# A change to a kernel

A Trainium2 kernel in raw Bass. Each change is traced through the code before it is run; then its result is given, and at the end why.

## The inputs

From the reference program:

~~~python
D_MODEL = 1024
BATCH = 1
SEQ = 512
DEPTH = 1
N_MIXERS = 2
N_HYENA_LAYERS = (DEPTH + N_MIXERS - 1) // N_MIXERS
N_NA_LAYERS = DEPTH // N_MIXERS
GRID_W = 64
RMS_EPS = 1e-6
HY_SHORT_CONV = 3
HY_EMB_DIM = 33
HY_N_BANDS = (HY_EMB_DIM - 1) // 2
HY_FILTER_WIDTH = 64
HY_FAST_DECAY_PCT = 0.3
HY_SLOW_DECAY_PCT = 1.5
HY_DECAY_TARGET = 1e-2
NA_HEADS = 16
NA_HEAD_DIM = D_MODEL // NA_HEADS
NA_KH = 8
NA_KW = 16
FFN_HIDDEN = -(-8 * D_MODEL // (3 * 256)) * 256
DEPTH_2 = 2
CHUNK = 64
N_MEM = 256
A_GROUPS = 4
A_GROUP_DIM = 128
A_WIDTH = A_GROUPS * A_GROUP_DIM
A_BLOCK = 128
FOX_HEADS = 8
FOX_HEAD_DIM = 64
FOX_WIDTH = FOX_HEADS * FOX_HEAD_DIM
Q_BLOCK = 128
POOL_WINDOWS = (2, 4, 8, 16)
POOL_GROUP_DIM = 128
POOL_WIDTH = len(POOL_WINDOWS) * POOL_GROUP_DIM
CONV_WIDTH = 512
CONV_K = 3
MIX_WIDTH = 1024
EVEN_IN = 2 * A_WIDTH + 3 * FOX_WIDTH + FOX_HEADS
ODD_IN = POOL_WIDTH + 3 * CONV_WIDTH
XA_HEADS = 4
XA_HEAD_DIM = 128
XA_WIDTH = XA_HEADS * XA_HEAD_DIM
def setup_inputs(seed=0):
    out = dict(first_inputs(seed))
    for name, value in second_inputs(seed + 1).items():
        if name != "x":
            out[name + "_2"] = value
    return out
def setup_inputs(seed=0):
    import zlib
    import numpy as np
    out = dict(_drawn_inputs(seed))
    spreads = {}
    factors = {'norm_ffn': 2.74,
     'hy_f_b1': 8.0,
     'hy_f_b2': 8.0,
     'hy_f_b3': 8.0,
     'hy_f_freq': 8.0,
     'g_xa_2': 8.0,
     'g_mem_2': 5.503,
     'xa_gq_2': 8.0,
     'xa_gk_2': 8.0,
     'e_g_qn_2': 6.017,
     'e_g_kn_2': 5.236,
     'o_s_pool_2': 2.932}
    for name, (base, spread) in spreads.items():
        noise = np.random.default_rng([zlib.crc32(name.encode()), seed]).standard_normal(out[name].shape)
        drawn = base * np.exp(spread * noise) if base else spread * noise
        out[name] = __import__('jax').numpy.asarray(drawn.astype(out[name].dtype))
    for name, factor in factors.items():
        out[name] = (out[name] * factor).astype(out[name].dtype)
    return out
~~~

## The kernel

This version passes the check below. Parts that the changes do not touch are left out, as marked.

~~~python
import math
from contextlib import ExitStack, contextmanager
import numpy as np
import concourse.bass as bass
from concourse import mybir
P = 128
T = 512
D = 1024
KT = D // P
TT = T // P
FF = -(-(8 * D) // (3 * 256)) * 256
FT = FF // P
# ... lines 13 to 15 left out
BLK_HALVES = (slice(0, HALF_BLK), slice(HALF_BLK, BLK))
EPS = 1e-6
NEG = -1e30
HEADS, HD = 8, 64
# ... lines 20 to 25 left out
HALF = D // 2
# ... lines 27 to 119 left out
def build(nc, ins, out):
# ... lines 121 to 160 left out
    def par(name, k=0, rows=P):
# ... lines 162 to 182 left out
    e_hi = put("e_hi", [P, TT, HALF], F32R)
    e_lo = put("e_lo", [P, TT, HALF], F32R)
    o_hi = put("o_hi", [P, TT, HALF], F32R)
    o_lo = put("o_lo", [P, TT, HALF], F32R)
    zpad_at = pos[0]
    s_hi = put("s_hi", [P, TT, HALF], F32R)
    s_lo = put("s_lo", [P, TT, HALF], F32R)
# ... lines 190 to 194 left out
    odd_part = late_h("odd_part", [P, 2, HALF])
    prod = late_h("prod", [P, 2, HALF])
    g_pm = at("g_pm", [P, 2, 2, 2, HALF], offset=tmp_at)
# ... lines 198 to 210 left out
    s_hi = [s_hi, at("s_hi1", [P, TT, HALF], F32R, offset=x_at)]
    s_lo = [s_lo, at("s_lo1", [P, TT, HALF], F32R, offset=x_at + 4 * TT * HALF)]
    x_again = at("x_again", [P, TT, D], offset=zpad_at)
    y_hi, y_lo, y_raw = [], [], []
    e_hi, e_lo, o_hi, o_lo = [[first, at(f"{name}1", [P, TT, HALF], F32R, offset=a_at + 4 * TT * HALF * i)]
                              for i, (name, first) in enumerate((("e_hi", e_hi), ("e_lo", e_lo), ("o_hi", o_hi), ("o_lo", o_lo)))]
    for half, start in enumerate((eo_at, a_at)):
# ... lines 218 to 262 left out
    def turned(pt, p, qt, j=None):
        t, qs = pt[qt // 2][p % len(pt[qt // 2])], slice(qt % 2 * P, (qt % 2 + 1) * P)
# ... lines 265 to 301 left out
    acc = ctx.enter_context(nc.psum_tensor("acc", [P, 4, 512], F32))
    aux = ctx.enter_context(nc.psum_tensor("aux", [P, 4, 512], F32))
    def sem(name):
        return ctx.enter_context(nc.semaphore(name))
# ... lines 306 to 310 left out
    acc_ready = sem("acc_ready")
    acc_free = sem("acc_free")
    aux_ready = sem("aux_ready")
    aux_free = sem("aux_free")
# ... lines 315 to 336 left out
    in_x_again = sem("in_x_again")
# ... lines 338 to 366 left out
    def half_inputs(eng, half):
        ch = slice(half * HALF, (half + 1) * HALF)
# ... lines 369 to 375 left out
    def _(pe):
        lo_seen, acc_freed, aux_freed = Count(w_lo_ready), Count(acc_free), Count(aux_free)
# ... lines 378 to 383 left out
        def open_acc(name=None):
            acc_mark[name] = n_acc[0]
            if n_acc[0] >= 4:
                pe.wait_ge(acc_free, acc_freed.next())
            n_acc[0] += 1
            return acc[:, (n_acc[0] - 1) % 4, :]
        def open_aux(name=None):
            if n_aux[0] >= 4:
                pe.wait_ge(aux_free, aux_freed.next())
            mark[name] = n_aux[0]
            n_aux[0] += 1
            return aux[:, (n_aux[0] - 1) % 4, :]
        def aux_result(name):
            pe.wait_ge(aux_free, mark[name] + 1)
# ... lines 398 to 405 left out
        def exact(o, l_hi, l_lo, r_hi, r_lo, start, stop):
            nc.tensor.matmul(o, l_hi, r_hi, start=start, stop=False)
            nc.tensor.matmul(o, l_hi, r_lo, start=False, stop=False)
            return nc.tensor.matmul(o, l_lo, r_hi, start=False, stop=stop)
        def acc_result(name):
            pe.wait_ge(acc_free, acc_mark[name] + 1)
        def wide_block(r_hi, r_lo, kt=KT, outs=2, between=None, wait_from=KT, n=T, rows=P, name=None,
                       inside=None, each=None, low_from=KT):
            wh, wl = block_in(kt, rows * outs, whole=kt * rows * outs <= HALF_BLK)
            for o in range(outs):
                bank = open_acc((name, o))
                for k in range(kt):
# ... lines 418 to 427 left out
                    cs = slice(o * rows, (o + 1) * rows)
                    last = exact(bank[0:rows, 0:n], wh[:, k, cs], wl[:, k, cs], r_hi[:, k, 0:n], r_lo[:, k, 0:n],
                                 k == 0, k == kt - 1)
                last.then_inc(acc_ready, 1)
# ... lines 432 to 434 left out
        def token_blocks(l_hi, l_lo, tiles, name=None, between=None, inside=None, at=None):
            banks = []
            for b in range(2):
                wh, wl = block_in(4, 512)
                for t in range(tiles):
                    if (b, t) == at:
                        inside()
                    if b == 0:
                        banks.append(open_acc((name, t)))
                    for k in range(4):
                        if t == 0 and k == 2:
                            second_half()
                        ts = slice(t * P, (t + 1) * P)
                        last = exact(banks[t], l_hi[:, 4 * b + k, ts], l_lo[:, 4 * b + k, ts], wh[:, k, :], wl[:, k, :],
                                     b == 0 and k == 0, b == 1 and k == 3)
                    if b == 1:
                        last.then_inc(acc_ready, 1)
# ... lines 452 to 456 left out
        def stats(sums=sumsq, wait=True):
            if wait:
                pe.wait_ge(acc_free, n_acc[0] - 2)
            bank = open_aux("stats")
            nc.tensor.matmul(bank, ones[:, :], sums[:, :], start=True, stop=True).then_inc(aux_ready, 1)
        def stats_columns(*sums):
            bank = open_aux("stats_columns")
# ... lines 464 to 467 left out
            last.then_inc(aux_ready, 1)
        def transposes(name, parts, in_acc=False):
            bank = open_acc(name) if in_acc else open_aux(name)
# ... lines 471 to 473 left out
            last.then_inc(acc_ready if in_acc else aux_ready, 1)
        def plain(name, l, r, rows=P, n=T):
            bank = open_aux(name)
            nc.tensor.matmul(bank[0:rows, 0:n], l, r, start=True, stop=True).then_inc(aux_ready, 1)
        def out_projection(r_hi, r_lo, ready=0, after_first=None, low_from=KT):
            for j in range(4):
                wide_block(r_hi, r_lo, wait_from=ready if j == 0 else KT, low_from=low_from if j == 0 else KT)
# ... lines 481 to 487 left out
        def layer(j):
            if j:
                pe.wait_ge(sine_ready, j)
            plain(("layer", j), (fw1, fw2, fw3)[j][:, :], (hbuf if j else feat)[:, :], rows=64)
        pe.wait_ge(in_ident, 16)
        pe.wait_ge(in_gain, 16)
        transposes("gain", [row_a[0:8, :]])
        def x_transposes(k):
            if k % 2 == 0:
                pe.wait_ge(in_x[k // 2], 16)
            transposes(("x", k), [x_tok[:, t, k * P:(k + 1) * P] for t in range(TT)])
        def parameters():
            pe.wait_ge(in_const, 16)
            pe.wait_ge(in_param, 16 * (len(PARAM_A) - 1 + len(PARAM_B) + len(PARAM_64)))
            transposes("param", [row_a[:, :], row_b[0:NCOL - P, :]])
            pe.wait_ge(in_filter, 16 * 4)
            layer(0)
        for k in range(3):
            x_transposes(k)
        def taps(half, n):
            if n == 0:
                pe.wait_ge(sine_ready, 3)
                pe.wait_ge(in_half[half], 48)
            last_taps = (half, n) == (1, TT - 1)
            for r in range(2):
                bank = open_aux(("taps", half, n, r))
                if last_taps and r:
                    for j in range(2):
                        open_aux(("spare", j))
                nc.tensor.matmul(bank, h3[:, n * P:(n + 1) * P], f_wout[:, r, :], start=True, stop=True)\
                    .then_inc(aux_ready, 3 if last_taps and r else 1)
        def x_stats():
            parameters()
            aux_result(("x", KT - 1))
            stats(wait=False)
        for b in range(12):
            between = {0: x_stats, 1: lambda: layer(1)}.get(b)
            each = (lambda k: x_transposes(k + 3) if k + 3 < KT else None) if b == 0 else None
            if b - 1 in TAPS_AFTER:
                between = lambda b=b: taps(*TAPS_AFTER[b - 1])
            wide_block(a_hi, a_lo, between=between, wait_from=0 if b == 0 else KT, each=each)
            if b == 2:
                layer(2)
        def signal(half, in_acc):
            for t in range(TT):
                par, j = t // 2, t % 2
                transposes(("s", half, t), [s_t[:, 4 * half + ct, 256 * j:256 * (j + 1)]
                                            .rearrange("c (n two) -> c two n", two=2)[:, par, :] for ct in range(4)],
                           in_acc=in_acc)
        def tap_norms():
            pe.wait_ge(tap_sum, 2 * TT)
            for j in range(3):
                open_aux(("no norm", j))
            bank = open_aux("norms")
            for h, sums in enumerate((sumsq, sq)):
                for ct in range(4):
# ... lines 544 to 565 stand in the diff
                pe.wait_ge(y_lo_ready, 2 * (2 * half + j + 1))
                for ct in range(4):
                    cs = slice(ct * P, (ct + 1) * P)
                    for odd in range(2):
                        ns = slice(256 * odd, 256 * (odd + 1))
                        for t in (j, 2 + j):
                            last = exact(banks[ct][:, ns], y_hi[half][:, 4 * odd + t, cs], y_lo[half][:, 4 * odd + t, cs],
                                         inv_hi[:, t, ns], inv_lo[:, t, ns], t == 0 and not odd, t == 3 and odd == 1)
                    if j == 1:
                        last.then_inc(acc_ready if in_acc else aux_ready, 1)
        pe.wait_ge(acc_free, 12)
# ... lines 577 to 583 stand in the diff
        forward("S", 0, 0, False, middle=lambda: signal(1, True))
        forward("G", 0, 1, True)
        forward("S", 0, 1, True)
        pe.wait_ge(eo_ready, 3 * TT)
        pe.wait_ge(late_eo_ready, TT)
        forward("G", 1, 0, False)
        acc_result(("s", 1, TT - 1))
        forward("S", 1, 0, False)
        forward("G", 1, 1, True)
        forward("S", 1, 1, True)
        block_done(24)
        pe.wait_ge(in_x_again, 16)
        for k in range(KT):
            transposes(("x again", k), [x_again[:, t, k * P:(k + 1) * P] for t in range(TT)])
        inv_hi, inv_lo = block_in(4, T, whole=True)
        inverse(0, False)
        inverse(1, True)
        block_done(4)
        operand(4)
        out_projection(c_hi, c_lo, ready=KT, low_from=4)
        def out_transposes(k, first):
            pe.wait_ge(acc_free, first + k + 1)
            transposes(("out", k), [x[:, k, t * P:(t + 1) * P] for t in range(TT)])
        def swiglu(last=False):
            wide_block(a_hi, a_lo, inside=stats, wait_from=0)
            wide_block(a_hi, a_lo)
            with counted_loop(pe, FT // 2 - 1, {lo_seen: 4, acc_freed: 4}):
                for _ in range(2):
                    wide_block(a_hi, a_lo)
            block_outs.extend([2, 2] * (FT // 2 - 2))
            n_acc[0] += 4 * (FT // 2 - 2)
            h_in, first = [0], n_acc[0]
            for pair in range(4):
                banks = []
                for k0, k1 in DOWN:
                    wh, wl = block_in(k1 - k0, 256)
                    for o in range(2):
                        if k0 == 0:
                            banks.append(open_acc())
                        cs = slice(o * P, (o + 1) * P)
                        for k in range(k0, k1):
                            if h_in[0] == k:
                                operand()
                                h_in[0] += 1
                            if o == 0 and k - k0 == 4:
                                second_half()
                            if last and (pair, o, k) == (3, 1, FT - 3):
                                out_transposes(6, first)
                            mm = exact(banks[o], wh[:, k - k0, cs], wl[:, k - k0, cs], h_hi[:, k, :], h_lo[:, k, :],
                                       k == 0, k == FT - 1)
                        if k1 == FT:
                            mm.then_inc(acc_ready, 1)
                    if k1 != FT:
                        mm.then_inc(w_passed, 1)
                    block_done(2 if k1 == FT else 0)
                    if last and pair and k0 == 0:
# ... lines 640 to 644 left out
        def even_sums():
            pe.wait_ge(acc_free, n_acc[0] - 2)
            stats_columns(sumsq, tmp[4])
        def even_roots():
            operand()
            for first in (40, 44):
                bank = open_aux("roots")
# ... lines 652 to 654 left out
                last.then_inc(aux_ready, 1)
        def gmlp(g):
            bank = open_aux(("gmlp", g))
# ... lines 658 to 660 left out
            last.then_inc(aux_ready, 1)
# ... lines 662 to 672 left out
        bank = open_acc("f")
        open_acc("f spare")
        for k in range(KT):
            last = exact(bank[0:8, :], wh[:, k, :], wl[:, k, :], a_hi[:, k, :], a_lo[:, k, :], k == 0, k == KT - 1)
        last.then_inc(acc_ready, 2)
# ... lines 678 to 688 left out
        def mixed_values(p):
# ... lines 690 to 692 left out
            bank = open_aux(("O", p))
            for i in range(2):
# ... lines 695 to 698 left out
                for kt in range(kts):
                    qs = slice(P if kt == kts - 1 else 0, 2 * P)
                    out_cs = slice(2 * P * i + qs.start, 2 * P * (i + 1))
                    for j in range(2):
                        cs = slice(HD * j, HD * j + P)
                        last = exact(bank[:, out_cs], v_hi[:, kt, p, cs], v_lo[:, kt, p, cs], hi[:, j, kt, qs], lo[:, j, kt, qs],
                                     kt == 0 and j == 0, kt == kts - 1 and j == 1)
            last.then_inc(aux_ready, 1)
        for what, p, qt in FOX_PE:
            n = P * (qt + 1)
            if what == "S":
                banks = [open_acc(("S", p, qt, j)) for j in range(2)]
                scores[0] += 2
                n = max(n, 2 * P)
                for l, r in ((q_hi, k_hi), (q_hi, k_lo), (q_lo, k_hi)):
                    for j in range(2):
                        rows = slice(HD * j, HD * (j + 1))
                        nc.tensor.matmul(banks[j][:, 0:n], l[rows, p, qt * P:(qt + 1) * P], r[rows, p, 0:n],
                                         start=l is q_hi and r is k_hi, stop=False)
                for j in range(2):
                    h, rows = 2 * p + j, slice(HD * j, HD * j + 40)
                    nc.tensor.matmul(banks[j][:, 0:n], sel_r[rows, h:h + 1].to_broadcast([40, P]), decay_r[rows, 0:n],
                                     start=False, stop=False)
                for j in range(2):
                    nc.tensor.matmul(banks[j][:, n - 2 * P:n], ident_r[:, :], mask_r if qt else mask_0,
                                     start=False, stop=True)                        .then_inc(acc_ready, 1)
            elif what == "T":
# ... lines 726 to 735 left out
        banks = [open_acc(("mixed", o)) for o in range(2)]
        for o in range(2):
            cs = slice(o * P, (o + 1) * P)
            for k in range(KT - 1):
# ... lines 740 to 743 left out
                exact(banks[o], wh[:, k, cs], wl[:, k, cs], ye_hi[:, k, :], ye_lo[:, k, :], k == 0, False)
# ... lines 745 to 747 left out
        for o in range(2):
            cs, k = slice(o * P, (o + 1) * P), KT - 1
            exact(banks[o], wh[:, k, cs], wl[:, k, cs], ye_hi[:, k, :], ye_lo[:, k, :], False, True).then_inc(acc_ready, 1)
# ... lines 751 to 754 left out
        def cross(layer):
# ... lines 756 to 759 left out
            def query_columns(first):
                bank = open_aux("query_columns")
# ... lines 762 to 770 left out
                last.then_inc(aux_ready, 1 if first == 0 else 3)
            def scores_of(h, parts=(0, 1)):
                acc_result((("query", layer, h // 2), h % 2))
                for j in parts:
                    bank = open_acc(("cross", layer, h, j))
                    scores[0] += 1
                    for e in range(2):
                        qs = slice((2 * j + e) * P, (2 * j + e + 1) * P)
                        last = exact(bank[:, e * M:(e + 1) * M], xq_hi[:, h, qs], xq_lo[:, h, qs],
                                     xk_hi[:, h, :], xk_lo[:, h, :], True, True)
                    last.then_inc(acc_ready, 1)
# ... lines 782 to 786 left out
            def mix(h):
# ... lines 788 to 790 left out
                hs = slice(h * P, (h + 1) * P)
                bank = open_aux(("mixed", layer, h))
                for m in range(2):
                    last = exact(bank, xv_hi[:, m, hs], xv_lo[:, m, hs], xpt_hi[h % 2][:, m, :], xpt_lo[h % 2][:, m, :],
                                 m == 0, m == 1)
                last.then_inc(aux_ready, 1)
# ... lines 797 to 805 left out
            value_banks = [open_aux(("value", layer, m)) for m in range(2)]
            def values(b):
                wh, wl = block_in(4, 512)
                for m in range(2):
                    ms = slice(m * P, (m + 1) * P)
                    for k in range(4):
                        if m == 0 and k == 2:
                            second_half()
                        last = exact(value_banks[m], m_hi[:, 4 * b + k, ms], m_lo[:, 4 * b + k, ms], wh[:, k, :], wl[:, k, :],
# ... lines 815 to 833 left out
            banks = [open_acc(("crossed", o)) for o in range(4)]
            def crossed(k, outs):
                aux_result(("mixed", layer, k))
                for o in outs:
                    cs = slice(o * P, (o + 1) * P)
                    last = exact(banks[o], wh[:, k, cs], wl[:, k, cs], xo_hi[:, k, :], xo_lo[:, k, :], k == 0, k == 3)
                    if k == 3:
                        last.then_inc(acc_ready, 1)
# ... lines 842 to 869 left out
        swiglu(last=True)
    @block.vector
    def _(dve):
        V = nc.vector
        acc_done, acc_read = Count(acc_ready), Count(acc_free)
        aux_done, aux_read = Count(aux_ready), Count(aux_free)
# ... lines 876 to 896 left out
        def take_acc():
            settle()
            dve.wait_ge(acc_ready, acc_done.next())
            n_acc[0] += 1
            return acc[:, (n_acc[0] - 1) % 4, :]
# ... lines 902 to 905 left out
        def take_aux():
            settle()
            dve.wait_ge(aux_ready, aux_done.next())
            n_aux[0] += 1
            return aux[:, (n_aux[0] - 1) % 4, :]
# ... lines 911 to 935 left out
        def halve(hi, lo, src, last=for_pe):
# ... lines 937 to 948 left out
        def add_square(k, sums, square, last=None):
# ... lines 950 to 957 left out
        def normed_sum(add, next_gain, after_second=None):
            late = []
            for k in range(KT):
# ... lines 961 to 965 left out
                operand_low(k, par(*next_gain(k)))
# ... lines 967 to 973 left out
        for k in range(KT):
            bank, gain = take_aux(), par("norm_mix", k)
# ... lines 976 to 979 left out
        def layer_argument(j):
            h = take_aux()[0:64, :]
            step(V.tensor_scalar(h, h, par("hy_f_b%d" % (j + 1), rows=64), par("hy_f_freq", rows=64), ALU.add, ALU.mult))
# ... lines 983 to 998 left out
        def normed_z(row, e):
            bank, z = take_acc(), zbuf[e]
            V.tensor_scalar(z[:, 0:T + 2:T + 1], par("hy_b_in", row).to_broadcast([P, 2]), -1.0, None, ALU.mult)
            signal_with(V.tensor_tensor(z[:, 1:T + 1], bank, rstd[:, :], ALU.mult), z_formed)
            return bank
        def convolved(part, ct, e, bank):
            z, row = zbuf[e], part * KT + ct
            acted()
            step(V.scalar_tensor_tensor(bank, z[:, 1:T + 1], par("hy_conv_w", 24 + row), bank, ALU.mult, ALU.add))
            dst = (x0[:, ct, :], s_t[:, ct, :], bank)[part]
            ins = V.scalar_tensor_tensor(dst, z[:, 2:T + 2], par("hy_conv_w", 48 + row), bank, ALU.mult, ALU.add)
# ... lines 1010 to 1039 left out
        def take_four(in_acc):
            settle()
            done, count = (acc_done, n_acc) if in_acc else (aux_done, n_aux)
# ... lines 1043 to 1045 left out
            return acc if in_acc else aux
        def free_four(ins, in_acc):
            freed = acc_read if in_acc else aux_read
# ... lines 1049 to 1051 left out
        def signal(half, in_acc):
            banks = take_four(in_acc)
            acted()
            free_four(V.tensor_tensor(s_lo[half][:, :, :], banks[:, :, :], s_hi[half][:, :, :].bitcast(F32), ALU.subtract),
                      in_acc)
        def filter_sums(f, in_acc):
            banks = take_four(in_acc)
            acted()
            V.tensor_tensor(g_pm[:, f, 1, :, :], banks[:, 0:2, :], odd_part[:, :, :], ALU.subtract)
            free_four(V.tensor_tensor(g_pm[:, f, 0, :, :], banks[:, 0:2, :], odd_part[:, :, :], ALU.add), in_acc)
        def both(bank):
            return bank.to_broadcast([P, 2, HALF])
        def signal_sums(in_acc, last=for_act):
            banks = take_four(in_acc)
            acted()
            step(V.tensor_tensor(banks[:, 2:4, :], banks[:, 0:2, :], odd_part[:, :, :], ALU.subtract))
            last(V.tensor_tensor(banks[:, 0:2, :], banks[:, 0:2, :], odd_part[:, :, :], ALU.add))
            settle()
        def sums_elsewhere(in_acc):
            done, freed, count = (acc_done, acc_read, n_acc) if in_acc else (aux_done, aux_read, n_aux)
# ... lines 1072 to 1074 left out
        def products(half, f, in_acc, inside=None):
            banks = acc if in_acc else aux
# ... lines 1077 to 1079 left out
            for sign in range(2):
# ... lines 1081 to 1083 left out
                g = g_pm[:, f, sign, :, :]
# ... lines 1085 to 1089 left out
            if f == 0:
                dve.wait_ge(acc_ready, acc_mark[("G", half, 1, 3)] + 1)
# ... lines 1092 to 1094 left out
            free_four(V.tensor_tensor(raw[:, 6 + f, :], banks[:, 0, :], prod[:, 1, :], ALU.subtract), in_acc)
        def by_parity(ap):
            return ap.rearrange("p (n two) -> p two n", two=2)
        def gated(half, ct, in_acc):
            k = 4 * half + ct
            bank = (take_acc() if in_acc else take_aux()).rearrange("p (two n) -> p two n", two=2)
            step(V.scalar_tensor_tensor(bank, bank, small[:, 32 + k:33 + k], by_parity(s_t[:, k, :]), ALU.mult, ALU.add))
            (free_acc if in_acc else free_aux)(V.tensor_tensor(by_parity(s_t[:, k, :]), bank, by_parity(x0[:, k, :]), ALU.mult))
# ... lines 1103 to 1110 left out
        for n in (2, 3):
            dve.wait_ge(eo_hi_ready, TT + n + 1)
            for hi, lo, j in ((e_hi, e_lo, 0), (o_hi, o_lo, 1)):
# ... lines 1114 to 1125 left out
        signal_sums(True, last=step)
# ... lines 1127 to 1137 left out
        normed_sum(lambda k, bank: V.scalar_tensor_tensor(x[:, k, :], bank, par("hy_b_out", k), x[:, k, :], ALU.add, ALU.add),
# ... lines 1139 to 1155 left out
        def final_residual():
            gains = slice(COL["norm_final"], COL["norm_final"] + KT), slice(COL["g_mix_2"], COL["g_mix_2"] + KT)
# ... lines 1158 to 1186 left out
        for k in range(KT):
            ins = V.scalar_tensor_tensor(x[:, k, :], x[:, k, :], par("norm_final", k), rms1, ALU.mult, ALU.mult)
# ... lines 1189 to 1200 left out
        dve.wait_ge(acc_free, acc_read.value())
        take_acc()
        f_bank = acc[:, (n_acc[0] - 1) % 4, :]
        take_acc()
        ins = V.tensor_tensor(gate[:, :], f_bank[0:8, :], rstd[0:8, :], ALU.mult)
        ins.then_inc(acc_free, 2)
# ... lines 1207 to 1220 left out
        def spatial_gate(g):
            bank = take_aux()
            step(V.scalar_tensor_tensor(bank.rearrange("p (n t) -> p n t", n=TT), bank.rearrange("p (n t) -> p n t", n=TT),
                                        par("e_g_v_2", g), bs_bc[:, g:g + 1, :].to_broadcast([P, TT, P]), ALU.mult, ALU.add))
# ... lines 1225 to 1232 left out
        def normalized_heads(raw, first, end):
            acted(end - first)
            bank = acc[:, (n_acc[0] + end - first - 1) % 4, :]
# ... lines 1236 to 1262 left out
        step(V.tensor_scalar(small[:, 1:2], par("e_g_qn_2"), HD ** -0.5, None, ALU.mult))
# ... lines 1264 to 1280 left out
        heads_low(k_hi, k_lo, par("e_g_kn_2"))
# ... lines 1282 to 1288 left out
        def next_aux():
            dve.wait_ge(aux_ready, aux_done.next())
            n_aux[0] += 1
            return aux[:, (n_aux[0] - 1) % 4, :]
        exp_done = {}
        for what, p, qt in FOX_DVE + [("O", PAIRS - 1, 0)]:
            n = P * (qt + 1)
            if what == "S":
                dve.wait_ge(acc_ready, acc_done.next(2))
# ... lines 1298 to 1300 left out
                for_act(V.tensor_reduce(small[:, 8 + 2 * qt:10 + 2 * qt], acc[:, b:b + 2, 0:n], axis=AX.X, op=ALU.max,
                                        negate=True))
            elif what == "R":
                dve.wait_ge(acc_free, exp_done[p, qt])
                signal_with(V.reciprocal(small[:, 24 + 2 * qt:26 + 2 * qt], small[:, 16 + 2 * qt:18 + 2 * qt]), inverted)
            elif what == "T":
# ... lines 1307 to 1315 left out
        def memory(layer):
# ... lines 1317 to 1319 left out
            for j in range(4):
                bank = take_aux()
                acted()
                for e in range(2):
                    k = 2 * j + e
                    ins = V.scalar_tensor_tensor(m_lo[:, k, :], bank[:, e * M:(e + 1) * M], par("g_mem_2", 8 * layer + k),
# ... lines 1326 to 1330 left out
        def cross(layer):
            key_gain, rk, rq = small[:, 1:2], small[:, 32:40], small[:, 96:112]
            step(V.scalar_tensor_tensor(key_gain, par("xa_gq_2", layer), XD ** -0.5, par("xa_gk_2", layer),
# ... lines 1334 to 1351 left out
            for m in range(2):
                bank = take_aux()
                acted()
                ms = slice(m * P, (m + 1) * P)
# ... lines 1356 to 1358 left out
            def columns(first):
                bank = take_aux()
                eps, cs = small[:, 72:76], slice(4 * first, 4 * first + 8)
# ... lines 1362 to 1364 left out
                half, t, y = bank[:, 16:24], bank[:, 24:32], rq[:, cs]
# ... lines 1366 to 1389 left out
            def inverse(h):
                dve.wait_ge(acc_free, exp_done[h])
                i = 4 * (h % 3)
                signal_with(V.reciprocal(small[:, 76 + i:80 + i], small[:, 8 + i:12 + i]), inverted)
            def turned_low(h):
                for j in range(2):
                    bank = take_aux()
                    acted()
                    js = slice(j * M, (j + 1) * M)
# ... lines 1399 to 1401 left out
            def value_low(m):
# ... lines 1403 to 1407 left out
                else:
                    ins.then_inc(aux_free, 3)
# ... lines 1410 to 1464 left out
        def gated_conv_out(j):
            for e in range(2):
                i = 2 * j + e
                t0 = tmp[e][:, :]
                step(V.tensor_scalar(t0, xg[e][:, 0:T], par("o_conv_w_2", i), None, ALU.mult))
                for tap in (1, 2):
                    step(V.scalar_tensor_tensor(t0, xg[e][:, tap:tap + T], par("o_conv_w_2", 4 * tap + i), t0,
# ... lines 1472 to 1479 left out
        for j in range(2):
            gated_conv_in(j)
            if j == 0:
                for g in range(4):
                    bank = take_aux()
                    acted()
                    ins = V.scalar_tensor_tensor(yo_lo[:, g, :], bank, par("o_s_pool_2", g), yo_hi[:, g, :].bitcast(F32),
# ... lines 1487 to 1506 left out
    def _(act):
        S = nc.scalar
        evac, results, steps, inputs = Count(acc_free), Count(act_result), Count(act_step), Count(act_input)
        outs_done, passed = Count(acc_ready), Count(w_passed)
        raw = [Count(r, 16) for r in raw_ready]
        n_split = [0]
        def split_next():
# ... lines 1514 to 1517 left out
            if b >= 2:
                outs = block_outs[b - 2]
                if outs:
                    act.wait_ge(acc_ready, outs_done.next(outs))
                else:
                    act.wait_ge(w_passed, passed.next())
            for half in BLK_HALVES:
                S.activation(w_hi[b % 2][:, half], w_raw[b % 2][:, half], ACT.Copy).then_inc(w_hi_ready, 1)
# ... lines 1526 to 1533 left out
        def evacuated(k=1):
            act.wait_ge(acc_free, evac.next(k))
        def new_x(k, gain, also=None):
            bank = acc[:, evac.n % 4, :]
            evac.next()
            given()
            result(S.activation(a_hi[:, k, :], x[:, k, :], ACT.Copy, scale=gain))
            if also:
                also(k)
            result(S.activation(bank, x[:, k, :], ACT.Square))
        def residual(gain, blocks=4, per=2, after_second=None):
            for b in range(blocks):
                for k in range(per * b, per * (b + 1)):
                    new_x(k, par(*gain(k)))
                    if k == per * (b + 1) - 1:
                        split_next()
                    if k == 1 and after_second:
                        after_second()
        act.dma_start(ca[:, 0:P], ins["const_a"][:, 0:P]).then_inc(in_ident, 16)
        act.dma_start(row_a[0:8, :], ins["norm_mix"].rearrange("a (r c) -> (a r) c", c=P)).then_inc(in_gain, 16)
        def sine(j):
            act.wait_ge(aux_free, mark[("layer", j)] + 1)
            S.activation(h3[:, :] if j == 2 else hbuf[:, :], hbuf[:, :], ACT.Sin).then_inc(sine_ready, 1)
        for k in range(KT):
            if k == 2:
                split_next()
            n = mark[("x", k)]
            act.wait_ge(aux_ready, n + 1)
            if k >= 2:
                act.wait_ge(aux_free, n - 1)
            S.activation(tmp[k % 2][:, :], aux[:, n % 4, :], ACT.Square)
            if k == 0:
                act.wait_ge(aux_free, n)
            result(S.activation(a_hi[:, k, :], aux[:, n % 4, :], ACT.Copy, scale=par("norm_mix", k)))
        split_next()
        sine(0)
        def windows(half, n):
            if n == 0:
                act.wait_ge(in_half[half], 48)
                step(S.activation(decay[:, :, :], decay[:, :, :], ACT.Abs))
            for r in range(2):
                ins_ = S.activation(window[r][:, :], decay[:, r, :], ACT.Exp, scale=c("negt", 1, n))
            result(ins_)
        def even_odd_hi(half, n):
            S.activation(e_hi[half][:, n, :], eo[:, 0, n, :], ACT.Copy)
            S.activation(o_hi[half][:, n, :], eo[:, 1, n, :], ACT.Copy).then_inc(eo_hi_ready, 1)
        def tap_halves(half, n):
            last = mark[("taps", half, n, 1)]
            act.wait_ge(eo_formed, TT * half + n + 1)
            if (half, n) != (0, 0):
                act.wait_ge(tap_sum, TT * half + n)
            S.activation(tap_abs[0][:, :], tap0[:, :], ACT.Abs)
            S.activation(tap_abs[1][:, :], aux[:, last % 4, :], ACT.Abs)                .then_inc(aux_free, 4 if (half, n) == (1, TT - 1) else 2)
            if half == 0:
                even_odd_hi(0, n)
            if (half, n) == (0, TT - 1):
                half_inputs(act, 1)
        for b in range(12):
# ... lines 1592 to 1598 stand in the diff
                    if b - 1 in TAPS_AFTER:
                        tap_halves(*TAPS_AFTER[b - 1])
                row = part * KT + 2 * j + e
                act.wait_ge(z_ready, 2 * b + e + 1)
# ... lines 1603 to 1609 stand in the diff
        def banks_of(name):
            if name in acc_mark:
                act.wait_ge(acc_ready, acc_mark[name] + 1)
                return acc
            act.wait_ge(aux_ready, mark[name] + 1)
            return aux
        def freed(name):
            if name in acc_mark:
                act.wait_ge(acc_free, acc_mark[name] + 1)
            else:
                act.wait_ge(aux_free, mark[name] + 1)
        def signal(half):
            banks = banks_of(("s", half, TT - 1))
            if half:
                act.wait_ge(eo_ready, 3 * TT)
                act.wait_ge(late_eo_ready, TT)
            result(S.activation(s_hi[half][:, :, :], banks[:, :, :], ACT.Copy))
        def skips(half):
            for ct in range(4):
# ... lines 1629 to 1641 stand in the diff
                if odd:
                    freed(("S", half, f, 3))
                ts = slice(4 * odd + f, 4 * odd + 4, 2)
                S.activation(y_hi[half][:, ts, :], y_raw[half][:, ts, :], ACT.Copy).then_inc(y_hi_ready, 1)
        def gated_high(half, ct):
            freed(("y", half, ct))
            k = 4 * half + ct
            ins_ = S.activation(c_hi[:, k, :], s_t[:, k, :], ACT.Copy)
            result(ins_) if half == 0 else ins_.then_inc(c_hi_ready, 1)
        signal(0)
        even_odd_hi(1, 0)
        even_odd_hi(1, 1)
        odd_copy("G", 0, 0)
        even_odd_hi(1, 2)
        even_odd_hi(1, 3)
        skips(0)
        freed(("G", 0, 0, 3))
        signal(1)
# ... lines 1660 to 1670 stand in the diff
        filter_copy(1, 1, True)
        act.wait_ge(g_summed, 3)
        odd_copy("S", 1, 1)
        for k in range(KT):
            n = mark[("x again", k)]
            act.wait_ge(aux_ready, n + 1)
            S.activation(x[:, k, :], aux[:, n % 4, :], ACT.Copy).then_inc(aux_free, 1)
        spectrum_high(1, 0)
        split_next()
        spectrum_high(1, 1)
        for half in range(2):
            for ct in range(4):
                if (half, ct) == (1, 3):
                    split_next()
                gated_high(half, ct)
        evac.next(28)
        residual(lambda k: ("norm_ffn", k))
        def hidden_pair(first):
            for j in range(2):
                if j:
                    split_next()
                evacuated()
                result(S.activation(tmp[j][:, :], tmp[j][:, :], ACT.Silu))
            for j in range(2):
                if j:
                    split_next()
                evac.next()
                given()
                result(S.activation(h_hi[:, first + j, :], tmp[2 + j][:, :], ACT.Copy))
        def swiglu(each):
            hidden_pair(0)
            before = n_split[0]
            with counted_loop(act, FT // 2 - 1, {raw[0]: 1, raw[1]: 1, outs_done: 4, evac: 4, inputs: 2}) as i:
                hidden_pair(2 * i + 2)
            n_split[0] = before + 2 * (FT // 2 - 1)
            for pair in range(4):
                split_next()
                split_next()
                for k in (2 * pair, 2 * pair + 1):
                    each(k)
                split_next()
        def final_square(k):
            S.activation(tmp[k % 2][:, :], x[:, k, :], ACT.Square, scale=par("norm_final", k))
        swiglu(lambda k: new_x(k, small[:, 80 + k:81 + k], also=final_square))
        for dst, src in ((w_sp[:, :, :], ins["e_w_s_2"][0].rearrange("g t s -> t g s")),
                         (bs_bc[:, :, :].rearrange("p g t -> p (g t)"),
                          ins["e_b_s_2"].rearrange("a g t -> a (g t)").to_broadcast([P, T])),
                         (sel_raw[:, :], ins["const_b"]),
                         (small[0:8, 0:1], ins["e_b_f_2"].rearrange("a h -> h a"))):
            act.dma_start(dst, src).then_inc(in_even, 16)
        split_next()
        for i in range(4):
            if i == 3:
                split_next()
            evacuated()
            S.activation(u_t[:, i, :], tmp[i][:, :], ACT.Gelu_apprx_tanh)
        S.activation(ident_r[:, :], ident, ACT.Copy)
        for i, scale in ((0, 0.0), (1, 1.0), (2, 0.0)):
            S.activation(masks[:, i * P:(i + 1) * P], c("mask", P) if scale else ident, ACT.Copy, scale=scale)
        act.wait_ge(in_even, 16 * 4)
        S.activation(sel_r[:, :], sel_raw[:, :], ACT.Copy)
        split_next()
        for t in range(TT):
# ... lines 1734 to 1736 left out
            act.wait_ge(acc_ready, n + 1)
            S.activation(g_tok[:, t, :], acc[:, n % 4, :], ACT.Gelu_apprx_tanh, scale=small[:, 40 + t:41 + t]).then_inc(acc_free, 1)
            act.wait_ge(acc_free, n + 1)
# ... lines 1740 to 1742 left out
        for t in range(TT):
            for g in range(4):
                v = g_tok[:, t, g * P:(g + 1) * P]
                ins_ = S.activation(v, v, ACT.Copy, scale=row_small[:, 16 + 4 * t + g:17 + 4 * t + g])
# ... lines 1747 to 1753 left out
        def spatial_high(g):
            given()
            result(S.activation(ye_hi[:, g, :], aux[:, mark[("gmlp", g)] % 4, :], ACT.Copy))
        def raw_squares(name, raw, first, end):
            for t in range(first, end):
                n = acc_mark[(name, t)]
                act.wait_ge(acc_ready, n + 1)
                S.activation(raw[:, t, :], acc[:, n % 4, :], ACT.Copy)
                result(S.activation(tmp[t][:, :], acc[:, n % 4, :], ACT.Square))
        def heads_high(name, hi, gain):
            for i in range(PAIRS):
                n = mark[(name, i)]
                act.wait_ge(aux_ready, n + 1)
                result(S.activation(hi[:, i, :], aux[:, n % 4, :], ACT.Copy, scale=gain))
# ... lines 1768 to 1780 left out
        heads_high("k", k_hi, par("e_g_kn_2"))
        split_next()
        for t in range(TT):
            n = acc_mark[("v", t)]
            act.wait_ge(acc_ready, n + 1)
            for j in range(2):
                ins_ = S.activation(one_of_pair(v_hi, t, j), by_pair(acc[:, n % 4, :])[:, :, j, :], ACT.Copy,
# ... lines 1788 to 1792 left out
        for what, p, qt in FOX_PE + [("O", PAIRS - 1, 0)]:
            n = P * (qt + 1)
            if what == "S":
                given()
                for j in range(2):
                    evac.next()
                    i = 2 * qt + j
                    bank = acc[:, acc_mark[("S", p, qt, j)] % 4, 0:n]
                    S.activation(prob_e[j][qt][:, :], bank, ACT.Exp, bias=small[:, 8 + i:9 + i],
                                 accum_out=small[:, 16 + i:17 + i]).then_inc(acc_free, 1)
                if (p, qt) == (2, 0):
                    split_next()
            elif what == "T":
                for j in range(1 if qt < 2 else 2):
                    m = mark[("T", p, qt, j)]
                    act.wait_ge(aux_ready, m + 1)
                    result(S.activation(turned(pt_hi, p, qt, j), from_bank(aux[:, m % 4, :], qt), ACT.Copy))
            else:
                m = mark[("O", p)]
                act.wait_ge(aux_ready, m + 1)
                result(S.activation(ye_hi[:, 4 + p, :], aux[:, m % 4, :], ACT.Copy))
        def load_memory(layer):
            act.dma_start(mem[:, :, :], ins["mem_2"][0].rearrange("(m p) d -> p m d", p=P)).then_inc(in_mem[layer], 16)
        def memory(layer):
# ... lines 1817 to 1821 left out
            for j in range(4):
                n = mark[("mem", layer, j)]
                act.wait_ge(aux_ready, n + 1)
                for e in range(2):
                    k = 2 * j + e
                    ins_ = S.activation(m_hi[:, k, :], aux[:, n % 4, e * M:(e + 1) * M], ACT.Copy,
                                        scale=par("g_mem_2", 8 * layer + k))
# ... lines 1829 to 1831 left out
        def cross(layer):
            def acc_bank(name):
                n = acc_mark[name]
                act.wait_ge(acc_ready, n + 1)
                return acc[:, n % 4, :]
            def aux_bank(name):
                n = mark[name]
                act.wait_ge(aux_ready, n + 1)
                return aux[:, n % 4, :]
            def query(i):
                bank = acc_bank((("query", layer, i // 2), i % 2))
                S.activation(sq_xq[:, i, :], bank, ACT.Square).then_inc(sq_ready, 1)
                result(S.activation(xq_hi[:, i, :], bank, ACT.Copy))
            def exponentials(h, parts=(0, 1)):
                for j in parts:
# ... lines 1847 to 1849 left out
                    if h >= 2:
                        for e in range(2):
                            c, m = 4 * h + 2 * j + e, 2 * i + e
                            shifted = S.activation(small[:, 88 + m:89 + m], small[:, 128 + m:129 + m], ACT.Copy,
# ... lines 1854 to 1860 left out
                    ins_.then_inc(acc_free, 1)
            def turned_high(h):
                for j in range(2):
                    bank = aux_bank(("turned", layer, h, j))
                    result(S.activation(xpt_hi[h % 2][:, :, j * M:(j + 1) * M], bank.rearrange("p (m q) -> p m q", m=2), ACT.Copy))
            def mixed_high(h):
                result(S.activation(xo_hi[:, h, :], aux_bank(("mixed", layer, h)), ACT.Copy))
# ... lines 1868 to 1874 left out
            for m in range(2):
                bank = aux_bank(("key", layer, m))
                result(S.activation(xk_hi[:, :, m * P:(m + 1) * P], bank.rearrange("p (h c) -> p h c", h=XH), ACT.Copy,
# ... lines 1878 to 1887 left out
            for m in range(2):
                act.wait_ge(values_ready, 2 * layer + m + 1)
                result(S.activation(xv_hi[:, m, :], aux[:, mark[("value", layer, m)] % 4, :], ACT.Copy,
# ... lines 1891 to 1903 left out
        swiglu(lambda k: new_x(k, par("g_mix_2", 8 + k)))
# ... lines 1905 to 1908 left out
        for j in range(2):
# ... lines 1910 to 1912 left out
            if j == 0:
                for g in range(4):
                    n = mark[("pool", g)]
                    act.wait_ge(aux_ready, n + 1)
                    result(S.activation(yo_hi[:, g, :], aux[:, n % 4, :], ACT.Copy, scale=par("o_s_pool_2", g)))
            for e in range(2):
# ... lines 1919 to 1921 left out
                result(S.activation(yo_hi[:, 4 + 2 * j + e, :], tmp[2 + e][:, :], ACT.Copy))
# ... lines 1923 to 1929 left out
    def _(pool):
# ... lines 1931 to 1940 left out
        def add_taps(half, n):
            pool.wait_ge(aux_free, mark[("taps", half, n, 1)] + 1)
# ... lines 1943 to 1949 left out
        def even_odd_lo(half, n):
            pool.wait_ge(eo_hi_ready, eo_seen.next())
            for hi, lo, j in ((e_hi, e_lo, 0), (o_hi, o_lo, 1)):
# ... lines 1953 to 1964 left out
        def spectrum_low(half, f):
            for odd in range(2):
                ts = slice(4 * odd + f, 4 * odd + 4, 2)
# ... lines 1968 to 1970 left out
        def filter_sums(half, f, freed, marks):
            pool.wait_ge(freed, marks[("G", half, f, 3)] + 1)
            nc.gpsimd.tensor_tensor(g_pm[:, f, 1, :, :], g_pm[:, f, 0, :, :], odd_part[:, :, :], ALU.subtract)
            nc.gpsimd.tensor_tensor(g_pm[:, f, 0, :, :], g_pm[:, f, 0, :, :], odd_part[:, :, :], ALU.add)\
# ... lines 1975 to 1978 left out
        filter_sums(0, 1, acc_free, acc_mark)
        spectrum_low(0, 0)
        filter_sums(1, 0, aux_free, mark)
        spectrum_low(0, 1)
        filter_sums(1, 1, acc_free, acc_mark)
# ... lines 1984 to 2029 left out
    def _(sp):
# ... lines 2031 to 2105 left out
        for k in range(KT):
            sp.wait_ge(aux_free, mark[("out", k)] + 1)
# ... lines 2108 to 2126 left out
~~~

## The check

Each version is built for the chip and then run in the instruction-level simulator with its race detector on. The run must end, and the outputs must be finite and agree with the reference within bounds. A version can fail by a data race, a semaphore race, a deadlock, NaN or inf, wrong values, a read of memory that it has not written, or a refusal by the build. The simulator fills memory that was never written with NaN and refuses most reads of bytes that still belong to an earlier tile.

## Change 1, to the kernel above

~~~diff
--- before.py
+++ after.py
@@ -544,22 +544,23 @@
                     last = nc.tensor.matmul(bank[:, 4 * h + ct:4 * h + ct + 1], sums[:, ct * P:(ct + 1) * P], ones[:, 0:1],
                                             start=True, stop=True)
             last.then_inc(aux_ready, 4)
-        def forward(what, half, f, in_acc, middle=None):
-            for par in range(2):
-                if par and middle:
+        def forward(what, half, f, in_acc, odd_first=True, middle=None):
+            banks = acc if in_acc else aux
+            for i in range(4):
+                par, trig = (1 - i // 2 if odd_first else i // 2), i % 2
+                if i == 2 and middle:
                     middle()
-                for trig in range(2):
-                    name = (what, half, f, 2 * par + trig)
-                    if what == "G":
-                        r_hi, r_lo = [tile[half] for tile in ((e_hi, e_lo), (o_hi, o_lo))[trig]]
-                    else:
-                        r_hi, r_lo = s_hi[half], s_lo[half]
-                    bank = open_acc(name) if in_acc else open_aux(name)
-                    cs = slice(256 * trig + P * f, 256 * trig + P * (f + 1))
-                    for n in (2 * par, 2 * par + 1):
-                        last = exact(bank, fwd_hi[:, n, cs], fwd_lo[:, n, cs], r_hi[:, n, :], r_lo[:, n, :],
-                                     n == 2 * par, n == 2 * par + 1)
-                    last.then_inc(acc_ready if in_acc else aux_ready, 1)
+                name = (what, half, f, "odd" if odd_first and i == 1 else i)
+                if what == "G":
+                    r_hi, r_lo = [tile[half] for tile in ((e_hi, e_lo), (o_hi, o_lo))[trig]]
+                else:
+                    r_hi, r_lo = s_hi[half], s_lo[half]
+                open_acc(name) if in_acc else open_aux(name)
+                cs = slice(256 * trig + P * f, 256 * trig + P * (f + 1))
+                for n in (2 * par, 2 * par + 1):
+                    last = exact(banks[:, 2 * par + trig, :], fwd_hi[:, n, cs], fwd_lo[:, n, cs], r_hi[:, n, :], r_lo[:, n, :],
+                                 n == 2 * par, n == 2 * par + 1)
+                last.then_inc(acc_ready if in_acc else aux_ready, 1)
         def inverse(half, in_acc):
             banks = [open_acc(("y", half, ct)) if in_acc else open_aux(("y", half, ct)) for ct in range(4)]
             for j in range(2):
@@ -577,7 +578,7 @@
         signal(0, False)
         fwd_hi, fwd_lo = block_in(TT, 512, whole=True)
         pe.wait_ge(eo_ready, 2 * TT)
-        forward("G", 0, 0, True)
+        forward("G", 0, 0, True, odd_first=False)
         tap_norms()
         aux_result(("s", 0, TT - 1))
         pe.wait_ge(acc_free, 24)
@@ -1592,7 +1593,7 @@
             j, part = b // 3, b % 3
             for e in range(2):
                 if e:
-                    if b == 0:
+                    if b <= 2:
                         split_next()
                     if b in (1, 2):
                         sine(b)
@@ -1603,7 +1604,7 @@
                 evac.next()
                 result(S.activation(acc[:, (2 * b + e) % 4, :], zbuf[e][:, 0:T], ACT.Identity,
                                     bias=small[:, 104 + row:105 + row], scale=par("hy_conv_w", row)))
-            if b:
+            if b > 2:
                 split_next()
             if b in TAPS_AFTER:
                 windows(*TAPS_AFTER[b])
@@ -1629,13 +1630,14 @@
                 k = 4 * half + ct
                 S.activation(s_t[:, k, :], s_t[:, k, :], ACT.Copy, scale=par("hy_skip", k))
         def odd_copy(what, half, f):
-            banks = banks_of((what, half, f, 3))
+            banks = banks_of((what, half, f, "odd" if what == "S" else 3))
             result(S.activation(odd_part[:, :, :], banks[:, 2:4, :], ACT.Copy))
         def filter_copy(half, f, in_acc):
             given()
+            banks, set_free = banks_of(("G", half, f, "odd")), acc_free if in_acc else aux_free
+            S.activation(odd_part[:, :, :], banks[:, 2:4, :], ACT.Copy).then_inc(set_free, 2)
             banks = banks_of(("G", half, f, 3))
-            S.activation(g_pm[:, f, 0, :, :], banks[:, 0:2, :], ACT.Copy)
-            S.activation(odd_part[:, :, :], banks[:, 2:4, :], ACT.Copy).then_inc(acc_free if in_acc else aux_free, 4)
+            S.activation(g_pm[:, f, 0, :, :], banks[:, 0:2, :], ACT.Copy).then_inc(set_free, 2)
         def spectrum_high(half, f):
             given()
             for odd in range(2):
@@ -1660,11 +1662,11 @@
         odd_copy("S", 0, 0)
         filter_copy(0, 1, True)
         skips(1)
-        spectrum_high(0, 0)
         act.wait_ge(g_summed, 1)
         odd_copy("S", 0, 1)
+        spectrum_high(0, 0)
+        filter_copy(1, 0, False)
         act.dma_start(x_again[:, :, :], ins["x"][0].rearrange("(t p) d -> p t d", p=P)).then_inc(in_x_again, 16)
-        filter_copy(1, 0, False)
         act.wait_ge(g_summed, 2)
         odd_copy("S", 1, 0)
         spectrum_high(0, 1)
~~~

### Trace

1. Hunks, in order.
 - `forward`: the order of the four products becomes odd parity first by default. The bank comes from `2 * par + trig`, not the open index. The second name becomes `"odd"`. PSUM acc and aux banks 0..3.
 - First `forward("G", 0, 0, True)` keeps the even-first order.
 - ACT projection loop: for b = 1, 2 `split_next()` moves from the end of the trip to e = 1, before `sine(b)`. w_hi, acc_ready, sine_ready.
 - `odd_copy` waits on `"odd"` for S. `filter_copy` copies banks 2, 3 first and frees 2, then banks 0, 1 and frees 2.
 - ACT tail: `odd_copy("S", 0, 1)` moves before `spectrum_high(0, 0)`, and `filter_copy(1, 0, False)` before the x_again DMA.

2. Loop of `forward` by hand. With odd_first: i=0 gives par 1, trig 0, bank 2, n in (2, 3); i=1 bank 3, name "odd"; i=2 par 0, bank 0, n in (0, 1); i=3 bank 1, name 3. With odd_first False, the bank is i. Operands per bank match the old ones: cs depends on trig, start and stop on n within the par. Each bank gets its own start, so no has_written clearing crosses products.

3. Is the group base a multiple of 4? Acc: 12 blocks of two outs give 24, then groups of four. Aux before signal: gain 1, x 8, param 1, layers 3, stats 1, taps 16, spares 2, total 32; then signal 4 and norms 4, so base 40. The open index and bank sets therefore stay within one group.

4. Names: `"odd"` has mark base+1, so `banks_of` waits for base+2: products into banks 2 and 3. The Trainium skill states that matmuls complete in program order, so both have landed. Name 3 remains base+3, so Pool's `marks[("G", half, f, 3)] + 1`, DVE's `("G", half, 1, 3)` and `freed(("S", half, f, 3))` still mean the full group. `odd_copy("G", 0, 0)` uses name 3, which that call creates. Name 1 is absent for odd_first calls; no printed line looks it up.

5. Can PE overwrite a bank that is still read, since the i-th open waits for only i+1 frees of the previous group while writing another bank?
 - Acc order: G00, s1, G01, S01, G11, S11. G01 follows s1, whose `free_four` is attached to one DVE read of all four banks; the helper's body is left out, but its name and four-count bookkeeping put one release there.
 - S01 after G01: ACT's first +2 follows the read of banks 2, 3. Opens i=0, 1 need +1, +2 and write banks 2, 3. Opens i=2, 3 need +3, +4, given only after the read of banks 0, 1. It matches. S11 after G11 is the same.
 - G11 follows S01, released by `free_four` in `products`.
 - Aux: norms, S00, G10, S10. G10 and S10 follow a DVE free of four and ACT's 2+2 respectively. S00 follows the norms group, whose data is in bank 3 and whose ready is one +4. S00's second product writes bank 3 after two frees. The DVE release of that group is left out; a single +4 would make it safe, and nothing printed shows otherwise.

6. PSUM conflict: ACT reads banks 2, 3 while PE writes 0, 1; then ACT reads 0, 1 while PE may write 2, 3 of the next group. The Trainium skill permits simultaneous accesses to different banks. DVE's `signal_sums` takes four, then waits `acted()`, so ACT has left banks 2, 3.

7. Reuse of `odd_part`. S00: ACT waited `freed(("G", 0, 0, 3))`, after DVE's reads. `filter_copy(0, 1)`: `given()` still precedes the copy. `odd_copy("S", 0, 1)`: preceded by g_summed 1, Pool's reads, and by the same earlier given. `filter_copy(1, 0)`: its `given()` is still the third. The givens run filter 01, spectrum 00, filter 10, spectrum 01 in both versions. The second cannot come from S01's `signal_sums`, because the old ACT met it before supplying S01's odd_part; so moving `odd_copy` earlier leaves the pairing intact. `spectrum_high` raises y_hi_ready rather than act_result, so DVE's `acted()` sequence is unchanged too.

8. Does the earlier `odd_copy("S", 0, 1)` close a cycle? It needs PE S01's odd products, which need acc_free +2 from the preceding `filter_copy(0, 1)`, and g_summed 1, which Pool gives before `spectrum_low(0, 0)`. Neither needs `spectrum_high(0, 0)`. No cycle.

9. x_again is at zpad_at, 4·1024·4 = 16384 bytes: exactly s_hi[0] and s_lo[0], 8192 each. Formerly `odd_copy("S", 0, 1)` waited for all of S01, PE's last read of those tiles. Now it waits for only half; products into banks 0, 1 still read them. Does the DMA race? `filter_copy(1, 0, False)` now stands before it and contains `banks_of(("G", 1, 0, 3))`. PE issues G10 after S01, and matmuls complete in order, so that count proves S01 finished. Closed. PE waits in_x_again only after S11, and ACT reaches the DMA without it.

10. Other weaker S waits: the x writes over s_hi[1] and s_lo[1] wait for "x again" transposes, issued after S11. Writes over e/o of a half keep DVE's full-G wait. `middle` still runs after two products, with `signal(1, True)` opening acc while S00 is in aux. G10 starts with n = 2, 3, but `eo_ready` 3*TT and `late_eo_ready` TT stand before it. g_pm copies stay behind their given, and Pool waits for all four frees before reading.

11. Splits: two before the loop (#0, #1), #2 at b=0. #3 at b=1, e=1 now waits acc_ready 4: block 1's outs use fresh banks 2, 3 and weights #1. Its `layer(1)` needs sine_ready 1, given before the loop by `sine(0)`. #4 at b=2, e=1 waits 6: block 2 uses weights #2 and frees of block 0. `layer(2)` comes after block 2, so waiting for block 2 before `sine(2)` is sound. For b=3 the split is at the end as before; the total of one per trip stands. Taps needing sine_ready 3 cannot precede block 3's between, since `layer(2)` follows block 2; `sine(2)` is issued without needing block 3. SP's raw loads are left out, but #3 and #4 ask only for buffers whose previous blocks were already split.

12. Forecast. The riskiest new access is the x_again DMA over s_hi[0]/s_lo[0] with the weakened S01 wait; `banks_of(("G", 1, 0, 3))` closes it. Next is odd-first reuse of banks, closed by the matching 2+2 frees; the remaining doubt is the unseen release of the norms group. No fault is shown, so the version is expected to pass.

Verdict before the run: it passes the check (chance of passing: 86 in 100).

### Result

The version passed the check.

## Why change 1 passed

A near version failed with a data race:

~~~text
RaceCondition: Single-core race (core 0)
WRITE(x_again_104) without proper synchronization with prior op READ(s_hi_82) which is PE instruction #764, but this WRITE is only synchronized with PE instructions through #755. The current op is SDMA packets on HWDGE queue of Activation (qActDynamicHW) engines 0,1,2,3,4,5,6,7,8,9,10,11,12,13,14,15 (#5 on engine 0).
Prior Instruction I-1083 :  PE Matmult out=[dt.float32@acc_set+512:[[2048, 128], [1, 512]]] in=[dt.float32r@s_hi_82_set:[[2048, 128], [1, 512]], dt.float32r@w_lo0_58_set+384:[[2048, 128], [1, 128]]] start_tensor_calc=False stop_tensor_calc=False tile_size=(128, 128) tile_position=(0, 0) 
[cut]
~~~

From that version to this one:

~~~diff
--- before.py
+++ after.py
@@ -1666,6 +1666,6 @@
         odd_copy("S", 0, 1)
         spectrum_high(0, 0)
+        filter_copy(1, 0, False)
         act.dma_start(x_again[:, :, :], ins["x"][0].rearrange("(t p) d -> p t d", p=P)).then_inc(in_x_again, 16)
-        filter_copy(1, 0, False)
         act.wait_ge(g_summed, 2)
         odd_copy("S", 1, 0)
~~~

The most fragile place is the `x_again` DMA. It lies at `zpad_at`: 4·1024·4 = 16384 bytes, exactly `s_hi[0]` and `s_lo[0]` at 8192 each. Before the change, `odd_copy("S", 0, 1)` waited for name 3, the whole group. It now waits for `"odd"`, the first two products, while those into banks 0 and 1 still read `s_hi[0]` and `s_lo[0]`.

The near version issued the DMA before `filter_copy(1, 0, False)`. Its message says the write is ordered only through PE #755, while #764 still reads `s_hi_82`. The operands identify that matmul. `acc_set+512` is bank 1, and `w_lo0` +384 is 256·1 + 128·1, so trig 1, f 1. It is the third matmul of the first `exact` in i = 3 of `forward("S", 0, 1, True)`: #755 + 6 + 3 = 764.

In this version `filter_copy(1, 0, False)` comes first. Its `banks_of(("G", 1, 0, 3))` waits on products PE issues after S01, and the Trainium skill says matmuls complete in program order. That rule and the line's position decide the case.

Bank reuse also holds: the first `.then_inc(set_free, 2)` follows the read of banks 2 and 3, which the next odd-first group overwrites first. The second follows the read of banks 0 and 1.

The trace in hindsight. The forecast was right. Step 9 decided it: it found the weakened S01 wait, the 16384-byte overlap and the closing line `banks_of(("G", 1, 0, 3))`, and the near version's message names that very pair. Steps 5 and 11 leaned on left-out lines: the `free_four` body, the DVE release of the norms group, `TAPS_AFTER` and SP's raw loads. The pass settles these for the simulator; on a chip they are not run.

To carry over. When a wait is narrowed from a whole product group to its first half, list every later overwrite of that group's inputs that relied on the full wait, here a DMA into aliased SBUF. Confirm that a wait that covers the group's last matmul, such as one on a later PE matmul, stands before each one.
